# A change to a kernel

A Trainium2 kernel in raw Bass. Each change is traced through the code before it is run; then its result is given, and at the end why.

## The inputs

From the reference program:

~~~python
D_MODEL = 1024
BATCH = 1
SEQ = 256
DEPTH = 2
HEAD_DIM = 64
MOBA_HEADS = D_MODEL // (2 * HEAD_DIM)
NSA_HEADS = D_MODEL // (2 * HEAD_DIM)
NSA_KV_GROUPS = 2
NSA_HPG = NSA_HEADS // NSA_KV_GROUPS
MOBA_BLOCK = 256
MOBA_TOPK = 3
CMP_LEN = 32
CMP_STRIDE = 16
SLC_BLOCK = 64
SLC_TOPN = 16
WINDOW = 512
Q_CHUNK = 128
RMS_EPS = 1e-6
NEG = -1e9
FORCE_BONUS = 1e4
MOBA_W = MOBA_HEADS * HEAD_DIM
NSA_W = NSA_HEADS * HEAD_DIM
KV_W = NSA_KV_GROUPS * HEAD_DIM
SPLITS = [MOBA_W] * 4 + [NSA_W] + [KV_W] * 6 + [3 * NSA_HEADS] + [NSA_W]
D_IN = sum(SPLITS)
GRID_W = 64
NA_HEADS = 16
NA_HEAD_DIM = D_MODEL // NA_HEADS
NA_WIN_H = 8
NA_WIN_W = 16
MLA_HEADS = 16
MLA_Q_LORA = D_MODEL // 4
MLA_KV_LORA = D_MODEL // 8
MLA_NOPE = 64
MLA_ROPE = 32
MLA_V = 64
ROPE_THETA = 10000.0
Q_BLOCK = 128
FFN_DIM = 2816
N_EXPERTS = 8
TOP_K = 2
EXPERT_DIM = 1792
NORM_EPS = 1e-6
_drawn_inputs = setup_inputs
def setup_inputs(seed=0):
    out = dict(first_inputs(seed))
    for name, value in second_inputs(seed + 1).items():
        if name != "x":
            out[name + "_2"] = value
    return out
def setup_inputs(seed=0):
    import zlib
    import numpy as np
    out = dict(_drawn_inputs(seed))
    spreads = {}
    factors = {'pe_k': 8.0,
     'na_rpb_2': 8.0,
     'mla_q_norm_2': 8.0,
     'mla_kv_norm_2': 8.0,
     'final_norm_2': 5.639}
    for name, (base, spread) in spreads.items():
        noise = np.random.default_rng([zlib.crc32(name.encode()), seed]).standard_normal(out[name].shape)
        drawn = base * np.exp(spread * noise) if base else spread * noise
        out[name] = __import__('jax').numpy.asarray(drawn.astype(out[name].dtype))
    for name, factor in factors.items():
        out[name] = (out[name] * factor).astype(out[name].dtype)
    return out
~~~

## The kernel

This version passes the check below. Parts that the changes do not touch are left out, as marked.

~~~python
from contextlib import ExitStack
import numpy as np
import concourse.bass as bass
from concourse import mybir
F32 = mybir.dt.float32
F32R = mybir.dt.float32r
ALU = mybir.AluOpType
ACT = mybir.ActivationFunctionType
AX_X = mybir.AxisListType.X
P = 128
D = 1024
S = 256
# ... lines 13 to 16 left out
RAW = 8
# ... lines 18 to 29 left out
EXPERTS = [f"moe{i}" for i in range(NEXP)]
PHASES = ["pre", "lay0", "lay1", "na", "ffn", "mla", "rt", "go"] + EXPERTS + ["more", "end"]
MORE = 2 * S // (P + 1)
ROUNDS = NEXP + MORE
REPS = {"more": MORE}
KIND = {"lay0": "lay", "lay1": "lay", **{p: "moe" for p in EXPERTS}}
LAY_FEAT = (0, 1, 4, 5)
LAY_PAIRS = 24
LAY_TICKS = LAY_PAIRS + 1
LAY_FILL = [(1, 2) if i % 4 == 3 and i < 16 else (1, 1) for i in range(18)] + [(0, 0)] * (LAY_TICKS - 18)
LAY_ADA = {1: 0, 4: 1, 9: 2, 10: 3, 12: 4, 15: 5}
LAY_OUT = {19: 2, 20: 2, 21: 2, 22: 2}
LAY_STEP = {0: ("w", 8), 1: ("ada", 1, 0), 2: ("ada", 1, 1), 3: ("w", 9), 4: ("ada", 2, 0), 5: ("w", 10), 6: ("ada", 3, 0),
            7: ("w", 11), 8: ("ada", 3, 1), 9: ("ada", 4, 0), 10: ("w", 13), 11: ("ada", 5, 0), 12: ("w", 14),
            13: ("ada", 5, 1), 14: ("w", 15), 16: ("w", 16), 18: ("w", 17), 20: ("w", 18), 23: ("w", 19)}
def lay_steps_before(tick):
    pieces = sum(a + b for a, b in LAY_FILL[:tick])
    out = sum(n for t, n in LAY_OUT.items() if t < tick)
    return 6 + pieces // 4 + (out >= 6) + (out >= 8)
def lay_slots_before(tick):
    return min(lay_steps_before(tick), 16) // 2
NA_PAIRS = 16
NA_TICKS = NA_PAIRS + 1
# ... lines 53 to 59 stand in the diff
MLA_FILL = (0, 1, 2, 3, 5)
MLA_ADA = {8: 10, 9: 11}
MLA_OUT = {8: 1, 9: 1, 10: 1, 11: 1, 12: 1, 13: 1, 15: 2, 16: 2}
def ada_steps(j):
    return [("ada", j, 0), ("ada", j, 1)]
def layer_steps(gates):
    place = [(6, 0, 0), (7, 0, 1), (8, 1, 0), (8, 1, 1), (9, 2, 0), (10, 2, 1), (10, 3, 0), (11, 3, 1),
             (12, 4, 0), (13, 4, 1), (13, 5, 0), (14, 5, 1)]
    if not gates:
        place[0:2] = [(3, 0, 0), (4, 0, 1)]
    out = []
    for n in range(20):
        out.append(("w", n))
        if gates and n in (2, 3, 4, 5):
            out.append(("ada", 4 + (n - 2) // 2, n % 2))
        out += [("ada", j + 6 * gates, half) for after, j, half in place if after == n]
    return out
def na_steps():
    halves = dict(zip(range(2, 14), (x for j in range(6) for x in ada_steps(j))))
    out = []
    for n in range(16):
        out.append(("w", n))
        if n in halves:
            out.append(halves[n])
# ... lines 84 to 106 stand in the diff
SPLITS = {p: sum(x[0] == "w" for x in STEPS[p]) for p in PHASES}
PARTS = {p: [x[1] for x in STEPS[p] if x[0] == "ada" and x[2] == 0] for p in PHASES}
NSTEPS = sum(len(STEPS[p]) * REPS.get(p, 1) for p in PHASES if p != "more")
def ffn_up(s):
    return 0 if s == 0 else 3 * s - 1
def ffn_down(s):
    return 3 * s + 4 if s < FFN_SLOTS - 1 else 3 * FFN_SLOTS - 1
def moe_up(s):
    return 2 * s if s < MOE_LAG else 3 * s - MOE_LAG
def moe_down(s):
    return min(3 * s + 2 * MOE_LAG + 2, 2 * MOE_SLOTS + s)
STEP_OF_SPLIT = {p: [i for i, x in enumerate(STEPS[p]) if x[0] == "w"] for p in PHASES}
def looped_places(size, n):
    body = {8: [1, 2, 3, 4, 5], 4: [0, 1, 2, 3, 0, 1, 2, 0, 3, 1, 0, 2, 3]}[size]
    out = list(range(size)) + body + list(range(size))
# ... lines 122 to 128 stand in the diff
    if wider:
        owner.update({size: ("x", -1), size + 1: ("turned", -1), size + 2: ("turned", -1), size + 3: ("turned", -1)})
    totals = {}
    for p in PHASES:
        n, reps = lengths[p], REPS.get(p, 1)
        if wider and p == EXPERTS[0]:
            turn, q = wider(turn[q:] + turn[:q]), 0
        if p == "more":
            turn, q = [r for r in turn[q:] + turn[:q] if r < size], 0
        order = looped_places(size, n) if reps > 1 else range(n)
        place[p], need[p] = [turn[(q + i) % len(turn)] for i in order], [None] * n
        for _ in range(reps):
            here = dict(totals)
            for i in range(n):
                last = owner[place[p][i]]
                if last is not None:
                    k = (last[0], last[1] + 1 - here.get(last[0], 0))
# ... lines 146 to 148 left out
                owner[place[p][i]] = (name, here.get(name, 0) + j)
            for name, n_ in (("raw_used", len(STEPS[p])), ("split_used", SPLITS[p])):
                totals[name] = totals.get(name, 0) + n_
        q = (q + n) % len(turn)
    return place, need
def raw_released(p, i):
    if STEPS[p][i][0] == "w":
        return "split_used", STEPS[p][i][1]
    return "raw_used", i
RAW_AT, RAW_NEED = ring_plan(RAW, {p: len(STEPS[p]) for p in PHASES}, raw_released, widened)
SPL_AT, SPL_NEED = ring_plan(SPL, SPLITS, lambda p, i: ("split_used", i))
COUNTS = {
    "ab": {"lay": 1, "na": 1, "ffn": 1, "mla": 2},
    "act": {"ffn": 22},
    "act_hi": {"ffn": 22, "moe": 7, "more": 7},
    "act_lo": {"moe": 7, "more": 7},
    "act_tok": {"moe": 7, "more": 7},
    "act_turned": {"moe": 7, "more": 7},
    "ada_sum": {"pre": 4, "lay0": 8, "lay1": 6, "na": 6, "ffn": 10, "mla": 2},
# ... lines 168 to 170 left out
    "bank3": {"pre": 4, "lay0": 8, "lay1": 6, "na": 6, "ffn": 10, "mla": 5},
# ... lines 172 to 175 left out
    "brow": {"pre": 1, "lay": 1, "na": 1, "ffn": 2},
# ... lines 177 to 181 left out
    "chosen": {"rt": 1},
    "ck_in": {"lay": 1},
    "clogits": {"lay": 1},
    "cmp1": {"lay": 1},
    "cmp2": {"lay": 1},
    "cmp_act": {"lay": 1},
    "cmp_kv": {"lay": 3},
    "cmp_tanh": {"lay": 1},
    "cmp_u": {"lay": 1},
    "cn": {"mla": 2},
    "consts": {"pre": 2},
    "counted": {"go": 1},
    "cout": {"lay": 2},
    "cout_used": {"lay": 2},
    "cprobs": {"lay": 2},
    "cprobs_t": {"lay": 1},
    "cpt": {"lay": 1},
    "cs_tanh": {"pre": 1},
# ... lines 200 to 206 stand in the diff
    "g_tanh": {"lay": 1},
    "gg": {"lay": 1},
    "gpost": {"lay": 1},
    "h": {"lay": 8, "na": 8, "ffn": 4, "mla": 8},
    "h_hi": {"lay": 8, "na": 8, "ffn": 4, "mla": 8},
    "hb": {"lay": 2, "na": 2, "ffn": 2, "mla": 2},
    "hb_act": {"lay": 4, "na": 4, "ffn": 4, "mla": 4},
    "hi": {"lay": 20, "na": 16, "ffn": 33, "mla": 9, "moe": 21, "more": 21},
    "k_sum": {"mla": 2},
    "kk": {"lay": 1},
    "kr": {"mla": 2},
    "kr_set": {"mla": 2},
    "lc_in": {"pre": 1},
    "logits": {"lay": 48, "na": 32, "mla": 16},
    "mc": {"mla": 1},
    "mean_sq": {"lay": 3, "mla": 4, "rt": 2, "end": 3},
    "mean_x": {"lay0": 2, "lay1": 3, "na": 3, "ffn": 3, "mla": 3},
    "o_used": {"lay": 6, "na": 4, "mla": 4},
    "out_half": {"ffn": 1},
    "out_m0": {"lay": 1, "na": 1, "ffn": 1, "mla": 1},
    "over": {"go": 1},
    "par_in": {"pre": 1},
    "probs": {"lay": 48, "na": 32, "mla": 32},
    "probs_t": {"lay": 24, "na": 16, "mla": 16},
    "pt": {"lay": 24, "na": 16, "mla": 16},
# ... lines 232 to 238 stand in the diff
    "router": {"mla": 1, "rt": 1},
    "row_of": {"end": 1},
    "row_w": {"end": 1},
    "rows_set": {"mla": 3},
    "rp_in0": {"na": 2},
    "rp_in1": {"na": 2},
    "rp_in2": {"na": 2},
    "rp_in3": {"na": 2},
    "rstd": {"lay": 2, "mla": 2, "rt": 2, "end": 2},
    "rstd_x": {"lay": 2, "na": 2, "ffn": 2, "mla": 2},
    "rwb": {"mla": 1},
    "saved": {"moe": 1, "more": 1},
    "saved_last": {"end": 1},
    "scores": {"lay": 24, "na": 16, "mla": 16},
    "sel": {"go": 2},
    "split_used": {"pre": 4, "lay": 20, "na": 16, "ffn": 33, "mla": 9, "moe": 21, "more": 21},
    "sq": {"lay": 3, "mla": 4, "rt": 2, "end": 3},
    "sq_x": {"lay0": 2, "lay1": 3, "na": 3, "ffn": 3, "mla": 3},
    "stored": {"end": 3},
    "tanh": {"ffn": 22, "moe": 7, "more": 7},
    "token_of": {"go": 1},
    "token_r": {"go": 1},
    "tokens": {"go": 1},
# ... lines 262 to 264 left out
    "x": {"pre": 2, "lay": 2, "na": 2, "ffn": 2, "mla": 2},
    "x_f": {"go": 1, "moe": 2, "more": 2},
    "x_f_dve": {"go": 1},
    "x_half": {"lay": 1, "na": 1, "ffn": 1, "mla": 1},
    "x_hi": {"go": 2, "moe": 2, "more": 2},
    "x_in": {"pre": 1},
    "x_in_rows": {"moe": 1, "more": 1},
    "x_kept": {"rt": 2},
    "x_picked": {"go": 2},
    "x_last": {"end": 3},
    "x_lo": {"go": 2, "moe": 2, "more": 2},
    "x_t": {"mla": 2, "rt": 2},
    "x_t_sb": {"mla": 2, "rt": 2},
    "x_turned": {"moe": 1, "more": 1},
    "xn": {"lay": 2, "na": 2, "ffn": 2, "mla": 2, "rt": 2},
    "y": {"pre": 1, "lay": 4},
# ... lines 281 to 284 left out
    "y_sb": {"moe": 1, "more": 1},
# ... lines 286 to 288 left out
    "zeros": {"pre": 2},
    "zeros_na": {"na": 2},
}
COUNTS.update({f"raw_in{r}": {p: RAW_AT[p].count(r) for p in PHASES} for r in range(RAW + MORE_RAW)})
class Signals:
# ... lines 294 to 299 left out
    def value(self, name, phase, rep, k):
        c = COUNTS.get(name, {})
        of = lambda p: c.get(p, c.get(KIND.get(p), 0))
        base = 0
        for p in PHASES:
            if p == phase:
                break
            base += of(p) * REPS.get(p, 1)
        per = of(phase)
        return base + k + (rep * per if per else 0)
class Count:
    def __init__(self, signals):
        self.sg = signals
        self.phase, self.rep = "pre", 0
        self.own, self.kept = {}, {}
    def enter(self, phase, rep=0):
        self.phase, self.rep = phase, rep
        self.own = self.kept[phase] = {}
    def resume(self, phase):
        self.phase, self.rep, self.own = phase, 0, self.kept[phase]
    def at(self, name, k, unit=1):
        v = self.sg.value(name, self.phase, self.rep, k)
        assert not isinstance(v, int) or v > 0, (name, self.phase, k, v)
        return self.sg.sem(name), v * unit
    def inc(self, name, unit=1):
        d = self.sg.made.setdefault(name, {})
        if not (isinstance(self.rep, int) and self.rep):
            d[self.phase] = d.get(self.phase, 0) + 1
        self.own[name] = self.own.get(name, 0) + 1
# ... lines 329 to 331 left out
def build(nc, dram):
    ctx = ExitStack()
    with ctx:
        at = [nc.sbuf_base + (-nc.sbuf_base) % 64]
# ... lines 336 to 342 left out
        raw = sb("raw", [P, RAW, STEP])
        wh = sb("w_hi", [P, SPL, STEP], F32R)
        wl = nc.alloc_sbuf_tensor_at("w_lo", [P, RAW, STEP], F32R, offset=at[0] - 4 * RAW * STEP - 4 * SPL * STEP)
# ... lines 346 to 429 left out
        raws, wls = ([raw[:, r, :] for r in range(RAW)], [wl[:, r, :] for r in range(RAW)])
# ... lines 431 to 441 left out
        row_no, before, token = rc[:, 0:S], rc[:, S:S + P], rc[:, S + P:S + P + MT]
# ... lines 443 to 466 left out
        def own_rows(phase):
            odd = phase in EXPERTS and EXPERTS.index(phase) % 2
            return slice(P, 2 * P) if odd else slice(0, P)
        def next_rows(phase):
            return own_rows(EXPERTS[EXPERTS.index(phase) + 1] if phase in EXPERTS[:-1] else "more")
# ... lines 472 to 538 left out
        def lay_pairs():
            out = []
            for gi, (b, m) in enumerate([(b, m) for b in ("sel", "win", "moba") for m in range(2)]):
# ... lines 542 to 573 left out
        def _(sp):
            e = Count(sg)
            def stream(phase, rep, base, stride):
                for i in range(len(STEPS[phase])):
# ... lines 578 to 582 left out
                    if phase == "pre" and i == 3:
                        sp.dma_start(x[:], dram["x"]).then_inc(*e.inc("x_in", 16))
                    if phase == "pre" and i == len(STEPS[phase]) - 1:
# ... lines 586 to 588 left out
            for p in PHASES[:PHASES.index("more")]:
                if p == "pre":
                    e.enter(p)
                    sp.dma_start(par[:], dram["par"]).then_inc(*e.inc("par_in", 16))
                if p == "moe0":
                    first = base
                if p != "pre":
                    e.enter(p)
                stream(p, 0, base, 0)
                base += len(STEPS[p])
            sp.wait_ge(*e.at("over", 0))
            count = overfull(sp)
            with sp.Fori(0, MORE) as rep:
                e.enter("more", rep)
                with sp.If(count > rep):
                    which = sp.value_load(over[0:1, bass.ds(rep + 1, 1)], min_val=0, max_val=NEXP - 1)
                    stream("more", which, first, len(STEPS["more"]))
            e.enter("end")
            for i, (m, cols) in enumerate(((0, slice(0, D)), (1, slice(0, 512)), (1, slice(512, D)))):
# ... lines 608 to 611 left out
        def _(pool):
            g = nc.gpsimd
            e = Count(sg)
            e.enter("pre")
# ... lines 616 to 651 left out
            e.enter("lay0")
            for m in range(MT):
                rstd(m + 1, [(m, m + 1, D)], "sq_x", "rstd_x", "mean_x")
            for block, following in (("lay0", "lay1"), ("lay1", "na")):
# ... lines 656 to 671 left out
            e.enter("rt")
            for m in range(MT):
                rstd(m + 1, [(m, m + 1, D)])
            e.enter("go")
# ... lines 676 to 686 left out
            for j, p in enumerate(EXPERTS):
# ... lines 688 to 699 left out
            for j in range(MORE):
                e.enter("more", j)
# ... lines 702 to 711 left out
            for m in range(MT):
                for i, dst in enumerate((ya, yb)):
# ... lines 714 to 720 left out
        def _(pe):
# ... lines 722 to 727 left out
            def arrived(n):
                pe.wait_ge(*e.at("raw_used", STEP_OF_SPLIT[e.phase][n] + 1))
# ... lines 730 to 734 left out
            def bank_free(b):
                if used.get(b, 0):
                    pe.wait_ge(*e.at(f"bank{b}", used.get(b, 0)))
                used[b] = used.get(b, 0) + 1
# ... lines 739 to 756 left out
            def feat_pieces(n, banks, order=(0, 1, 2, 3), fresh=False):
                for kh in range(2):
                    w = arrived(n + kh)
                    for ks in ((0, 1), (2, 3)) if fresh else ((0, 1, 2, 3),):
                        if fresh:
                            pe.wait_ge(*e.at("h", 2 * kh + ks[-1] // 2 + 1))
                        for i, f in enumerate(order):
                            b = banks[i // 2]
                            if kh == 0 and ks[0] == 0 and i % 2 == 0:
                                bank_free(b)
                            for k in ks:
                                kt = kh * 4 + k
                                lhs = [a[:, k * 512 + f * P:k * 512 + (f + 1) * P] for a in w]
                                last = mm3(PS[:, b, (i % 2) * S:(i % 2 + 1) * S], lhs, (hh[:, kt, :], hl[:, kt, :]),
                                           kt == 0 and i % 2 == 0, kt == KT - 1)
                            if i == 3 and ks[-1] == 3:
                                last.then_inc(*e.inc("split_used"))
                            yield
            def tok_slot(n, banks, width, first=True, fresh=False):
                for _ in tok_pieces(n, banks, width, first, fresh):
                    pass
            def feat_slot(n, banks, order=(0, 1, 2, 3), fresh=False):
# ... lines 779 to 785 stand in the diff
                    for c in range(4):
                        last = t.matmul(PS[:, 3, c:c + 1], a[:, c * P:(c + 1) * P], ones[:, 0:1],
                                        start=True, stop=True)
                else:
                    if j % 6 == 4:
                        pe.wait_ge(*e.at("brow", 0 if e.phase == "mla" else j // 6 + (e.phase != "lay0"), 16))
                    t.matmul(PS[:, 3, :], ones[:], a, start=True, stop=False)
                    c = (j % 6 - 4) * 512
                    last = t.matmul(PS[:, 3, :], ones[0:1, :], brow[0:1, c:c + 512], start=False, stop=True)
                last.then_inc(*e.inc("ada_sum"))
            def turn(src, banks_free=4, first=0, second=0, bank=0):
                def part(b, m):
                    for k in range(2):
                        kt = 2 * b + k
                        c = (k * 2 + m) * P
                        last = t.transpose(PS[:, 4 + b, c:c + P], src[:, m, kt * P:(kt + 1) * P], ident)
# ... lines 802 to 812 left out
            def layer(l):
                e.resume("lay0") if l == 0 else e.enter("lay1")
# ... lines 815 to 875 left out
                def values(i):
# ... lines 877 to 881 left out
                    for a, h in enumerate(u["heads"]):
# ... lines 883 to 926 left out
                if l == 1:
                    turn(xn_l, first=4)
# ... lines 929 to 931 left out
                if l == 0:
                    ada(4)
                tok_slot(4, LAY_BANK[4:6], 280)
                if l == 0:
                    ada(5)
# ... lines 937 to 941 left out
                for i in range(LAY_TICKS):
# ... lines 943 to 950 left out
                    if i == 0:
                        if l == 0:
                            pe.wait_ge(*e.at("bank3", 2))
                        cmp1()
                    if i in (2, 5):
                        pe.wait_ge(*e.at("bank3", used[3]))
# ... lines 957 to 966 left out
                    if i in LAY_ADA and i != 4:
                        ada(unit + LAY_ADA[i])
# ... lines 969 to 976 left out
                    for _ in range(LAY_OUT.get(i, 0) // 2):
# ... lines 978 to 980 left out
                    if i == 4:
                        pe.wait_ge(*e.at("clogits", 1))
                        ada(unit + LAY_ADA[i])
# ... lines 984 to 987 left out
                    for _ in range(LAY_OUT.get(i, 0) // 2):
# ... lines 989 to 1001 left out
            def ffn():
                def down(s):
                    w = arrived(ffn_down(s))
                    pe.wait_ge(*e.at("act", 2 * (s + 1)))
                    ends = s == FFN_SLOTS - 1
                    order = ([(k, m, c) for k in range(2) for m in range(MT) for c in range(2)] if not ends else
                             [(k, 0, c) for k in range(2) for c in range(2)] +
                             [(k, 1, c) for c in range(2) for k in range(2)])
                    for k, m, c in order:
                        lhs = [a[:, s % 2, k, m * P:(m + 1) * P] for a in (ah, al)]
                        rhs = [a[:, k * D + c * 512:k * D + (c + 1) * 512] for a in w]
                        last = mm3(PS[:, 4 + 2 * m + c, :], lhs, rhs, s == 0 and k == 0, ends and k == 1)
                        if ends and (k, m, c) == (1, 0, 1):
                            last.then_inc(*e.inc("out_m0"))
                        if ends and (k, m, c) == (1, 1, 0):
                            last.then_inc(*e.inc("out_half"))
                    last.then_inc(*e.inc("split_used"))
# ... lines 1019 to 1025 stand in the diff
                pe.wait_ge(*e.at("x_in_rows", k, 16))
                for kt in range(KT):
                    last = t.transpose(PS[:, 6 + kt // 4, (kt % 4) * P:(kt % 4 + 1) * P],
                                       xt[:, kt * P:(kt + 1) * P], ident)
                last.then_inc(*e.inc("x_turned"))
            def expert(first=False):
                def up(s):
                    for kh in range(2):
                        if s == 0:
                            pe.wait_ge(*e.at("x_lo", kh - 1))
                        w = arrived(moe_up(s) + kh)
                        for k in range(4):
                            kt = kh * 4 + k
                            last = mm3(PS[:, s % 2, :], (hh[:, kt, own_rows(e.phase)], hl[:, kt, own_rows(e.phase)]),
                                       [a[:, k * 512:(k + 1) * 512] for a in w], kt == 0, kt == KT - 1)
                        last.then_inc(*e.inc("split_used"))
# ... lines 1042 to 1062 left out
                for s in range(2, MOE_SLOTS):
# ... lines 1064 to 1067 left out
                    if first and s == 3:
                        e.resume("go")
# ... lines 1070 to 1072 left out
                        e.resume("moe0")
# ... lines 1074 to 1085 left out
            def experts():
                e.enter("go")
# ... lines 1088 to 1107 left out
                e.enter("moe0")
# ... lines 1109 to 1113 left out
                with pe.Fori(0, MORE) as rep:
                    e.enter("more", rep)
# ... lines 1116 to 1119 left out
            e.enter("pre")
            pe.wait_ge(*e.at("par_in", 1, 16))
            pe.wait_ge(*e.at("consts", 2))
            for j in range(2):
                ada(j)
            e.enter("lay0")
            turn(xn_l)
            e.resume("pre")
            for j in range(2, 4):
                ada(j)
            for l in range(2):
                layer(l)
            def neighbourhood():
# ... lines 1133 to 1182 left out
                            yield
                def out_sums():
                    pe.wait_ge(*e.at("h", 5))
                    for c in range(2):
                        yield from out_piece(0, 0, c)
                    pe.wait_ge(*e.at("h", 6))
                    yield from out_piece(0, 1, 0)
                    pe.wait_ge(*e.at("h", 7))
                    for c in range(2):
                        yield from out_piece(1, 0, c)
                    yield from out_piece(0, 1, 1)
                    pe.wait_ge(*e.at("h", 8))
                    for c in range(2):
                        yield from out_piece(1, 1, c)
                turn(xn_n, first=4)
# ... lines 1198 to 1205 stand in the diff
                    next(fill)
                for b in LAY_BANK[1:6]:
                    pe.wait_ge(*e.at(f"bank{b}", 1))
                scores(0)
                for i in range(NA_TICKS):
                    if i == 7:
                        for q in (6, 7, 8, 9):
                            pe.wait_ge(*e.at(f"bank{LAY_BANK[q]}", lay_uses(q)))
                    if i == 10:
                        for q in (10, 11):
                            pe.wait_ge(*e.at(f"bank{LAY_BANK[q]}", lay_uses(q)))
# ... lines 1217 to 1223 stand in the diff
                    if i == 13:
                        pe.wait_ge(*e.at("h", 6))
# ... lines 1226 to 1232 stand in the diff
                        turn_o(2, 3)
                    if i >= 3 and NAPAIRS[i - 2]["first"]:
                        values(i - 2)
                    for _ in range(NA_FILL[i][0]):
                        next(fill)
                    for _ in range(NA_OUT.get(i, 0) // 2):
                        next(out)
                    if i < NA_PAIRS:
                        turn_probs(i)
                    for _ in range(NA_FILL[i][1]):
                        next(fill)
                    for _ in range(NA_OUT.get(i, 0) - NA_OUT.get(i, 0) // 2):
                        next(out)
                    if i == 1 or i >= 1 and not NAPAIRS[i - 1]["first"]:
                        values(i - 1)
# ... lines 1248 to 1254 left out
            turn(xn_f, second=4, bank=0)
# ... lines 1256 to 1270 left out
            def latent():
# ... lines 1272 to 1299 left out
                def k_sums(half, banks):
                    w = arrived(3)
                    for i, b in enumerate(banks):
# ... lines 1303 to 1308 left out
                def v_sums(half, banks):
                    w = arrived(3)
                    for m, b in enumerate(banks):
# ... lines 1312 to 1381 left out
                turn(xn_m, 2)
# ... lines 1383 to 1402 left out
                for i in range(MLA_TICKS):
# ... lines 1404 to 1412 left out
                    if i == 14:
                        pe.wait_ge(*e.at("bank3", used[3]))
# ... lines 1415 to 1419 left out
                    for _ in range(MLA_OUT.get(i, 0) // 2):
# ... lines 1421 to 1423 left out
                    if i in MLA_ADA:
                        ada(MLA_ADA[i])
                    for _ in range(MLA_OUT.get(i, 0) - MLA_OUT.get(i, 0) // 2):
# ... lines 1427 to 1443 left out
            e.enter("rt")
# ... lines 1445 to 1451 left out
        def _(act):
# ... lines 1453 to 1476 left out
            def squares_end(xn):
                for i, (m, cols, col) in enumerate(((0, slice(0, D), 0), (1, slice(0, 512), 1), (1, slice(512, D), 6))):
# ... lines 1479 to 1496 left out
                def hi(b):
                    a.activation(hh[:, 2 * b:2 * b + 2, :], hb[:, (2 * b) % 4:(2 * b) % 4 + 2, :],
                                 ACT.Copy).then_inc(*e.inc("h_hi"))
                act.wait_ge(*e.at("ab", 1))
                scaled(1)
                act.wait_ge(*e.at("hb", 1))
                hi(0)
                act.wait_ge(*e.at("hb_act", 2))
                hi(1)
                scaled(3)
                act.wait_ge(*e.at("hb", 2))
                hi(2)
                act.wait_ge(*e.at("hb_act", 4))
                hi(3)
                hi_to(LEAD)
# ... lines 1512 to 1518 stand in the diff
                else:
                    ins = a.activation(gate[buf][:, (j6 - 4) * 512:(j6 - 3) * 512], PS[:, 3, :], ACT.Copy)
                ins.then_inc(*e.inc("bank3"))
            def summed(n):
                act.wait_ge(*e.at("split_used", n + 2))
            def ffn():
                for s in range(FFN_SLOTS):
                    n = ffn_up(s)
                    hi_to(n + 2 + LEAD)
                    summed(n)
                    for f in range(2):
                        q = 2 * s + f
                        if q >= 4:
                            act.wait_ge(*e.at("act", q - 3))
                        a.activation(hb[:, q % 4, :], PS[:, gbank(q), 0:S], ACT.Tanh,
                                     scale=0.5).then_inc(*e.inc("tanh"))
                    for f in range(2):
                        q = 2 * s + f
                        act.wait_ge(*e.at(f"bank{gbank(q)}", uses_to(q)))
                        if s >= 2:
                            act.wait_ge(*e.at("split_used", ffn_down(s - 2) + 1))
                        a.activation(ah[:, s % 2, f, :], hb[:, q % 4, :], ACT.Copy).then_inc(*e.inc("act_hi"))
# ... lines 1541 to 1547 stand in the diff
                square(xn_m, 0)
            def x_f(i):
                act.wait_ge(*e.at("x_turned", 1))
                act.wait_ge(*e.at("x_lo", 0))
                for kt in range(4 * i, 4 * i + 4):
                    ins = a.activation(xg[:, kt, :], PS[:, 6 + i, (kt % 4) * P:(kt % 4 + 1) * P], ACT.Identity,
                                       scale=ab[:, 0, kt:kt + 1], bias=ab[:, 1, kt:kt + 1])
                ins.then_inc(*e.inc("x_f"))
            def x_hi():
                for i in range(2):
                    act.wait_ge(*e.at("x_f", i + 1))
                    a.activation(hh[:, 4 * i:4 * i + 4, next_rows(e.phase)], xg[:, 4 * i:4 * i + 4, :],
                                 ACT.Copy).then_inc(*e.inc("x_hi"))
            def keep_rows(block, name="y_sb"):
                for c in range(2):
                    ins = a.activation(ysb[:, c * 512:(c + 1) * 512], PS[:, 4 + c, :], ACT.Copy)
# ... lines 1564 to 1566 left out
            def expert(block):
# ... lines 1568 to 1571 left out
                turned = 5 if e.phase == "moe0" else 4
                for s in range(MOE_SLOTS):
# ... lines 1574 to 1585 left out
                    if s == turned + 1 and e.phase != "more":
                        x_hi()
                act.wait_ge(*e.at("saved", 1, 16))
                if e.phase == "more":
# ... lines 1590 to 1592 left out
            def experts():
                e.enter("go")
# ... lines 1595 to 1601 left out
                for i, name in enumerate(("x_f", "x_f_dve")):
# ... lines 1603 to 1605 left out
                e.resume("moe0")
                expert(0)
                for i, p in enumerate(EXPERTS[1:]):
# ... lines 1609 to 1614 left out
                with act.Fori(0, MORE) as rep:
                    e.enter("more", rep)
# ... lines 1617 to 1627 left out
            e.enter("pre")
# ... lines 1629 to 1633 left out
            ada_out(0, 1)
            act.wait_ge(*e.at("x_in", 1, 16))
            e.enter("lay0")
# ... lines 1637 to 1640 left out
            e.resume("pre")
            ada_out(1, 1)
            e.resume("lay0")
            hi_to(1)
            e.resume("pre")
            ada_out(2, 1)
            e.resume("lay0")
            hi_to(2)
            e.resume("pre")
            ada_out(3, 1)
            e.resume("lay0")
            def layer(l):
                unit = 6 if l == 0 else 0
                if l == 1:
                    e.resume("lay1")
# ... lines 1656 to 1705 left out
                def exp(i):
                    u = PAIRS[i]
                    n = u["nk"]
                    for k, h in enumerate(u["heads"]):
# ... lines 1710 to 1729 left out
                if l == 0:
                    ada_out(4, 1)
# ... lines 1732 to 1738 left out
                if l == 0:
                    ada_out(5, 1)
                    get_brow(1)
                exp(0)
                for i in range(LAY_TICKS):
# ... lines 1744 to 1767 left out
                    if i in LAY_ADA:
                        ada_out(unit + LAY_ADA[i], 1)
# ... lines 1770 to 1780 left out
                following, xn = (("lay1", xn_l), ("na", xn_n))[l]
                start(following)
                e.resume(f"lay{l}")
                for c, col in enumerate((3, 7)):
# ... lines 1785 to 1793 left out
            def neighbourhood():
# ... lines 1795 to 1828 left out
                        part = lgp[:, i % 3, k * S:(k + 1) * S]
                        a.activation(part, part, ACT.Exp, bias=mn(c), scale=-1.0,
                                     accum_out=sm(c)).then_inc(*e.inc("probs"))
                def copy_pt(i):
                    act.wait_ge(*e.at("probs_t", i + 1))
                    if i >= 2:
                        act.wait_ge(*e.at("pv", i - 1))
                    a.activation(ptn[:, i % 2, :], PS[:, PS_PT, :], ACT.Copy).then_inc(*e.inc("pt"))
                def hi_part(n, half, m, bank):
                    act.wait_ge(*e.at("turned", 4 + n))
                    act.wait_ge(*e.at("split_used", 12))
                    a.activation(hh[:, 4 * half:4 * half + 4, m * P:(m + 1) * P],
                                 PS[:, bank, :].rearrange("p (k s) -> p k s", k=4), ACT.Copy).then_inc(*e.inc("h_hi"))
                hi_to(5)
                slot(0)
# ... lines 1844 to 1851 stand in the diff
                        exp(i + 1)
                    if i < NA_PAIRS:
                        copy_pt(i)
                    for s in range(max(na_steps_before(i) // 2, 3), na_steps_before(i + 1) // 2):
                        slot(s)
                    if i in NA_ADA:
                        ada_out(NA_ADA[i], 0)
                    if 3 <= i < 7:
                        j = i - 3
                        act.wait_ge(*e.at("logits", 2 * (5 + j)))
                        act.dma_start(rp[:, j], dram["rp"][:, 4 + j]).then_inc(*e.inc(f"rp_in{j}", 16))
                    if i == 8:
                        hi_part(1, 0, 0, 3)
                    if i == 11:
                        hi_part(2, 0, 1, 3)
# ... lines 1867 to 1877 left out
            def latent():
# ... lines 1879 to 1885 left out
                for m in range(MT):
# ... lines 1887 to 1890 left out
                    for i, (c0, c1) in enumerate(((0, 256), (256, 384))):
# ... lines 1892 to 1904 left out
                def keys(half, banks):
                    act.wait_ge(*e.at("k_sum", half + 1))
                    for i, b in enumerate(banks):
# ... lines 1908 to 1913 left out
                def rows(half, banks):
                    for m, b in enumerate(banks):
# ... lines 1916 to 1940 left out
                for i in range(MLA_TICKS):
# ... lines 1942 to 1953 left out
                    if i in MLA_ADA:
                        ada_out(MLA_ADA[i], 2)
# ... lines 1956 to 1964 left out
            def routing():
                e.enter("rt")
# ... lines 1967 to 1983 left out
                e.enter("moe0")
# ... lines 1985 to 1990 left out
                e.resume("rt")
                normed(0)
                e.resume("moe0")
                hi_to(2)
                e.resume("rt")
# ... lines 1996 to 2001 left out
                e.resume("moe0")
# ... lines 2003 to 2007 left out
        def _(dve):
# ... lines 2009 to 2015 left out
            def raw_to(n):
                ph = e.phase
                for i in range(done[0], min(n, len(STEPS[ph]))):
                    step, r = STEPS[ph][i], RAW_AT[ph][i]
                    if step[0] == "w":
                        s = SPL_AT[ph][step[1]]
                        dve.wait_ge(*e.at("hi", step[1] + 1))
                        v.tensor_tensor(wls[r], raws[r], wh[:, s, :].bitcast(F32),
                                        ALU.subtract).then_inc(*e.inc("raw_used"))
                        dve.wait_ge(*e.last("raw_used"))
                    elif step[0] == "ada":
                        _, j, kh = step
                        dve.wait_ge(*e.at(f"raw_in{r}", sum(q == r for q in RAW_AT[ph][:i + 1]), 16))
                        dst = acc[:, j % 2, :]
                        if kh == 0:
                            q = PARTS[ph].index(j)
                            if q >= 2:
                                dve.wait_ge(*e.at("ada_sum", q - 1))
                        c = cs[:, 0 if ph in ("pre", "lay0") else 1, :]
                        for k in range(4):
                            kt = kh * 4 + k
                            w = raw[:, r, k * 512:(k + 1) * 512]
                            if kt == 0:
                                ins = v.tensor_scalar(dst, w, c[:, kt:kt + 1], None, ALU.mult)
                            else:
                                ins = v.scalar_tensor_tensor(out=dst, in0=w, scalar=c[:, kt:kt + 1], in1=dst,
                                                             op0=ALU.mult, op1=ALU.add)
                            if k < 3:
                                link(ins)
                            else:
                                ins.then_inc(*e.inc("raw_used"))
                                dve.wait_ge(*e.last("raw_used"))
                    done[0] = i + 1
            def split_to(n):
                ph = e.phase
                n = min(n, SPLITS[ph])
                raw_to(STEP_OF_SPLIT[ph][n - 1] + 1)
# ... lines 2053 to 2067 left out
            def norm(xn, wa, wb):
                if e.phase != "lay0":
# ... lines 2070 to 2091 left out
            def make_ab(buf, bcol, gpre=None):
                dve.wait_ge(*e.at("bank3", 0))
# ... lines 2094 to 2113 left out
            def ffn():
# ... lines 2115 to 2136 left out
                raw_to(999)
# ... lines 2138 to 2149 left out
            def other_tokens():
                e.resume("go")
# ... lines 2152 to 2154 left out
                e.resume("moe0")
            def weights():
                e.resume("go")
                dve.wait_ge(*e.at("rexp", 1))
                e.resume("moe0")
# ... lines 2160 to 2164 left out
            def expert(first=False):
# ... lines 2166 to 2187 left out
                if e.phase == "more":
# ... lines 2189 to 2191 left out
            def experts():
                e.enter("go")
# ... lines 2194 to 2233 left out
                e.resume("moe0")
# ... lines 2235 to 2240 left out
                with dve.Fori(0, MORE) as rep:
                    start("more", rep)
# ... lines 2243 to 2245 left out
            def place_rows():
# ... lines 2247 to 2266 left out
                for i, r in enumerate((first, second)):
# ... lines 2268 to 2274 left out
            e.enter("pre")
# ... lines 2276 to 2280 left out
            raw_to(5)
            e.enter("lay0")
            for m in range(MT):
                normed(xn_l, m)
            e.resume("pre")
            raw_to(99)
            def layer(l):
                if l == 0:
                    e.resume("lay0")
                    done[0] = 0
                else:
                    e.resume("lay1")
# ... lines 2293 to 2296 left out
                def gate_post():
                    if l == 0:
                        dve.wait_ge(*e.at("bank3", 2))
# ... lines 2300 to 2302 left out
                def steps_to(kind, n, half=None):
                    step = ("w", n) if kind == "w" else ("ada", n + 6 * (l == 0), half)
                    raw_to(STEPS[e.phase].index(step) + 1)
                def logits(i):
# ... lines 2307 to 2312 left out
                    for k, h in enumerate(u["heads"]):
# ... lines 2314 to 2486 left out
                raw_to(999)
# ... lines 2488 to 2496 left out
                following, xn = (("lay1", xn_l), ("na", xn_n))[l]
                hand_on(following)
                halves = [slice(c * 512, (c + 1) * 512) for c in range(2)]
                for c in range(2):
                    dve.wait_ge(*e.at("split_used", 19 + c))
                    dve.wait_ge(*e.at("sq", 2 + c))
                    link(v.tensor_tensor(scaled_y[:, 1, halves[c]], PS[:, PS_OUT[1] + c, :], gate[0][:, halves[c]],
                                         ALU.mult))
                dve.wait_ge(*e.at("rstd", 2))
                for c, name in enumerate(("x_half", "x")):
                    v.scalar_tensor_tensor(out=x[:, 1, halves[c]], in0=scaled_y[:, 1, halves[c]],
                                           scalar=st[:, s_rs + 3:s_rs + 4], in1=x[:, 1, halves[c]],
# ... lines 2509 to 2584 left out
            def latent():
# ... lines 2586 to 2677 left out
                logits(0)
                for i in range(MLA_TICKS):
                    if i + 1 < NA_PAIRS:
                        logits(i + 1)
                    if i >= 5 and i % 4 == 1:
                        finish((i - 5) // 4)
                    if i == 7:
                        lo_part(1, 0, 0, 0)
                    if i == 11:
                        lo_part(2, 0, 1, 2)
                    if i == 14:
                        lo_part(3, 1, 0, 3)
                    if i in MLA_FILL[1:]:
                        queries(1, MLA_FILL.index(i) - 1)
                    if i == 1:
# ... lines 2693 to 2700 stand in the diff
                        split_to(9)
                finish(3)
                lo_part(4, 1, 1, 5)
                dve.wait_ge(*e.at("out_m0", 1))
                link(v.tensor_tensor(scaled_y[:, 0, :], PS[:, 0:2, :].rearrange("p a b -> p (a b)"),
                                     gate[1][:], ALU.mult))
                v.tensor_tensor(x[:, 0, :], x[:, 0, :], scaled_y[:, 0, :], ALU.add).then_inc(*e.inc("x"))
                dve.wait_ge(*e.last("x"))
                start("moe0")
                split_to(1)
                e.resume("mla")
                dve.wait_ge(*e.at("split_used", 9))
                for c in range(2):
                    half = slice(c * 512, (c + 1) * 512)
                    link(v.tensor_tensor(scaled_y[:, 1, half], PS[:, 2 + c, :], gate[1][:, half], ALU.mult))
# ... lines 2716 to 2719 left out
            e.enter("rt")
            e.resume("moe0")
            split_to(2)
            e.resume("rt")
# ... lines 2724 to 2751 left out
            dve.wait_ge(*e.at("bank3", 0))
# ... lines 2753 to 2820 left out
def kernel(**inputs):
# ... lines 2822 to 2835 left out
    def halves(w):
        return [ktiles(w[:512]), ktiles(w[512:])]
    def emit(phase, splits, ada):
        for step in STEPS[phase]:
            if step[0] == "w":
                put(splits[step[1]])
            else:
                u, j = divmod(step[1], 6)
                put(halves(ada[u][:, j * 512:(j + 1) * 512])[step[2]])
# ... lines 2845 to 2850 left out
    def mlp_blocks(gu, down, slots, lag):
# ... lines 2852 to 2854 left out
        out = list(halves(ups[0]))
        for s in range(1, slots):
            out += halves(ups[s])
# ... lines 2858 to 2860 left out
    emit("pre", [], units[0:1])
    nsa = np.concatenate([np.arange(h * HD, (h + 1) * HD) for j in range(4) for h in (j, 4 + j)])
    cks = []
    for l in range(2):
# ... lines 2865 to 2870 left out
        blocks = [b for s in slots for b in halves(s)]
        out = [halves(a["w_out"][l][:, c:c + 512]) for c in (0, 512)]
# ... lines 2873 to 2877 left out
    out = [halves(wo[:, c:c + 512]) for c in (0, 512)]
    emit("na", [b for s in slots for b in halves(s)] + [out[c][half] for half in range(2) for c in range(2)], [units[3]])
# ... lines 2880 to 2889 left out
    out = [halves(wo[:, c:c + 512]) for c in (0, 512)]
    emit("mla", halves(down) + [
# ... lines 2892 to 2944 left out
~~~

## The check

Each version is built for the chip and then run in the instruction-level simulator with its race detector on. The run must end, and the outputs must be finite and agree with the reference within bounds. A version can fail by a data race, a semaphore race, a deadlock, NaN or inf, wrong values, a read of memory that it has not written, or a refusal by the build. The simulator fills memory that was never written with NaN and refuses most reads of bytes that still belong to an earlier tile.

## Change 1, to the kernel above

~~~diff
--- before.py
+++ after.py
@@ -53,7 +53,7 @@
 NA_AHEAD = 2
 NA_FILL = [(1, 2)] * 6 + [(1, 1)] * 2 + [(0, 0)] * (NA_TICKS - 8)
 NA_OUT = {9: 1, 10: 1, 11: 1, 12: 1, 13: 1, 14: 1, 15: 2, 16: 2}
-NA_ADA = {1: 1, 4: 2, 6: 3, 10: 4, 13: 5}
+NA_ADA = {1: 2, 4: 3, 6: 4, 10: 5}
 def na_steps_before(tick):
     return 6 + (NA_AHEAD + sum(a + b for a, b in NA_FILL[:tick])) // 4
 MLA_TICKS = NA_TICKS
@@ -84,23 +84,24 @@
     return out
 def ffn_steps():
     out, n = [], 0
+    halves = [x for j in range(12) for x in ada_steps(j)]
     for s in range(FFN_SLOTS):
         out += [("w", n), ("w", n + 1)]
         n += 2
         if s >= 1:
-            out += ada_steps(s - 1) + [("w", n)]
+            k = 3 if 6 <= s < 10 else 2
+            out += halves[:k] + [("w", n)]
+            halves = halves[k:]
             n += 1
     return out + [("w", n)]
-def mla_steps():
-    out = [("w", n) for n in range(9)]
-    return out[:7] + ada_steps(10) + ada_steps(11) + out[7:]
+FFN_ADA = {**{s: (s - 1,) for s in range(1, 7)}, 7: (6, 7), 8: (8,), 9: (9,)}
 STEPS = {
     "pre": [x for j in range(4) for x in ada_steps(j)],
     "lay0": layer_steps(True),
     "lay1": layer_steps(False),
     "na": na_steps(),
     "ffn": ffn_steps(),
-    "mla": mla_steps(),
+    "mla": [("w", n) for n in range(9)],
 }
 STEPS.update({p: [("w", i) for i in range(3 * MOE_SLOTS)] for p in EXPERTS + ["more"]})
 STEPS = {p: STEPS.get(p, []) for p in PHASES}
@@ -122,7 +123,7 @@
     assert len(out) == n
     return out
 def widened(turn):
-    return turn[2:6] + [RAW + 2, RAW + 3, RAW + 1] + turn[0:2] + turn[6:8] + [RAW]
+    return turn[0:4] + [RAW + 2, RAW + 3, RAW + 1] + turn[4:8] + [RAW]
 def ring_plan(size, lengths, released, wider=None):
     place, need, turn, q = {}, {}, list(range(size)), 0
     owner = {r: None for r in range(size)}
@@ -200,7 +201,7 @@
     "cscores": {"lay": 1},
     "down_m0": {"mla": 1},
     "downs_done": {"end": 1},
-    "dve": {"pre": 26, "lay0": 94, "lay1": 82, "na": 47, "ffn": 89, "mla": 41, "rt": 10, "go": 23, "moe0": 11, "moe1": 7, "moe2": 7, "moe3": 7, "moe4": 7, "moe5": 7, "moe6": 7, "moe7": 7, "more": 7},
+    "dve": {"pre": 26, "lay0": 94, "lay1": 82, "na": 47, "ffn": 101, "mla": 29, "rt": 10, "go": 23, "moe0": 11, "moe1": 7, "moe2": 7, "moe3": 7, "moe4": 7, "moe5": 7, "moe6": 7, "moe7": 7, "more": 7},
     "dve_end": {"end": 22},
     "final": {"end": 3},
     "fnorm": {"rt": 1},
@@ -232,7 +233,7 @@
     "pv": {"lay": 24, "na": 16, "mla": 16},
     "q_sum": {"mla": 6},
     "ranked": {"go": 1},
-    "raw_used": {"pre": 8, "lay0": 36, "lay1": 32, "na": 28, "ffn": 53, "mla": 13, "moe": 21, "more": 21},
+    "raw_used": {"pre": 8, "lay0": 36, "lay1": 32, "na": 28, "ffn": 57, "mla": 9, "moe": 21, "more": 21},
     "rc": {"rt": 1},
     "rexp": {"go": 1},
     "rmax": {"go": 1},
@@ -779,7 +780,10 @@
                 for _ in feat_pieces(n, banks, order, fresh):
                     pass
             def ada(j):
-                pe.wait_ge(*e.at("raw_used", [i for i, s in enumerate(STEPS[e.phase]) if s == ("ada", j, 1)][0] + 1))
+                if e.phase == "mla":
+                    pe.wait_ge(*e.at("raw_used", 0))
+                else:
+                    pe.wait_ge(*e.at("raw_used", STEPS[e.phase].index(("ada", j, 1)) + 1))
                 bank_free(3)
                 a = acc[:, j % 2, :]
                 if j % 6 < 4:
@@ -1019,7 +1023,8 @@
                 for s in range(FFN_SLOTS):
                     feat_slot(ffn_up(s), (gbank(2 * s), gbank(2 * s + 1)), (0, 2, 1, 3), fresh=s == 0)
                     if s >= 1:
-                        ada(s - 1)
+                        for j in FFN_ADA.get(s, ()):
+                            ada(j)
                         down(s - 1)
                 down(FFN_SLOTS - 1)
             def turn_tokens(k):
@@ -1198,8 +1203,9 @@
                 keep_warm(2, 0)
                 tok_slot(0, LAY_BANK[0:2], 512, fresh=True)
                 feat_slot(2, LAY_BANK[2:4])
+                ada(0)
                 feat_slot(4, LAY_BANK[4:6])
-                ada(0)
+                ada(1)
                 keep_warm(3, 4)
                 fill, out = projections(), out_sums()
                 for _ in range(NA_AHEAD):
@@ -1217,7 +1223,7 @@
                     if i + 1 < NA_PAIRS:
                         scores(i + 1)
                     if i == 8:
-                        pe.wait_ge(*e.at("bank3", 4))
+                        pe.wait_ge(*e.at("bank3", 5))
                         turn_o(0, 3)
                     if i == 10:
                         pe.wait_ge(*e.at("h", 5))
@@ -1226,7 +1232,7 @@
                     if i in NA_ADA:
                         ada(NA_ADA[i])
                     if i == 11:
-                        pe.wait_ge(*e.at("bank3", 5))
+                        pe.wait_ge(*e.at("bank3", 6))
                         turn_o(1, 3)
                     if i == 14:
                         pe.wait_ge(*e.at("bank3", 6))
@@ -1512,7 +1518,7 @@
             def get_brow(unit):
                 act.dma_start(brow[:], dram["brow"][unit]).then_inc(*e.inc("brow", 16))
             def ada_out(j, buf):
-                act.wait_ge(*e.at("ada_sum", PARTS[e.phase].index(j) + 1))
+                act.wait_ge(*e.at("ada_sum", (j - 10 if e.phase == "mla" else PARTS[e.phase].index(j)) + 1))
                 j6 = j % 6
                 if j6 < 4:
                     ins = a.activation(modc[:, buf, j6 * 4:j6 * 4 + 4], PS[:, 3, 0:4], ACT.Copy)
@@ -1541,7 +1547,8 @@
                     if s >= 1:
                         if s == 7:
                             get_brow(5)
-                        ada_out(s - 1, 1 if s - 1 < 6 else 2)
+                        for j in FFN_ADA.get(s, ()):
+                            ada_out(j, 1 if j < 6 else 2)
                         hi_to(ffn_down(s - 1) + 1 + LEAD)
                 hi_to(SPLITS["ffn"])
                 start("mla")
@@ -1844,8 +1851,9 @@
                 hi_to(7)
                 slot(1)
                 hi_to(9)
+                ada_out(0, 0)
                 slot(2)
-                ada_out(0, 0)
+                ada_out(1, 0)
                 exp(0)
                 for i in range(NA_TICKS):
                     if i + 1 < NA_PAIRS:
@@ -2693,8 +2701,6 @@
                         split_to(6)
                     if i == 2:
                         split_to(7)
-                    if i in (3, 4, 5, 6):
-                        raw_to(STEPS["mla"].index(("ada", 10 + (i - 3) // 2, (i - 3) % 2)) + 1)
                     if i == 7:
                         split_to(8)
                     if i == 14:
~~~

### Trace

1. Hunks in order.
   - `NA_ADA` runs parts 2,3,4,5 at ticks 1,4,6,10 (bank 3, `acc`, `modc`/`gate` buffer 0).
   - `ffn_steps` streams all 12 parts, `mla_steps` goes, and `FFN_ADA` is new.
   - `widened` gets a different slot order.
   - `dve` becomes ffn 101, mla 29. `raw_used` becomes ffn 57, mla 9.
   - PE `ada` in mla waits for `raw_used` 0.
   - PE ffn loops over `FFN_ADA`.
   - PE na has `ada(0)` after slot 2 and `ada(1)` after slot 4. Its bank3 waits become 5 and 6.
   - ACT `ada_out` uses `j - 10` in mla, follows `FFN_ADA` in ffn, and is reordered in na.
   - DVE loses the `raw_to` calls of mla ticks 3 to 6.

2. Counts. In ffn, s=1..5 takes 2 halves each (10), s=6..9 takes 3 each (12), s=10 takes 2, so 24 halves. With 33 splits that is 57, and mla is 9. Each half has three `link` calls, so four moved halves move 12: 89+12=101 and 41-12=29. `ada_sum` is ffn 1 per s=1..6, 2 at s=7, 1 at s=8 and 9, so 10, with mla 2. That matches the unchanged tables, and `bank3` in ffn is also 10.

3. Are the halves streamed before PE asks? Group 6 finishes j=5 and half of 6, group 7 finishes 6 and 7, group 8 finishes 8 and half of 9, group 9 finishes 9 and 10, group 10 finishes 11. `FFN_ADA` asks for 5 at s=6, 6 and 7 at s=7, 8 at s=8, 9 at s=9. Each is complete in its own group, ahead of that group's down split.

4. Is `acc[:, j % 2, :]` overwritten too early? DVE waits for `ada_sum` q-1 at q>=2. For j=9 that is 8, which is `ada(7)`. For j=10 it is 9, `ada(8)`. For j=11 it is 10, `ada(9)` at s=9. All lie within the ten ffn increments, so `acc` ends ffn with 10 in half 0 and 11 in half 1, and the mla stream writes neither.

5. Can s=7 form a cycle? PE runs `ada(6)`, then `ada(7)`, whose `bank_free(3)` needs ACT's `ada_out(6)`. ACT reaches that only after the act_hi copies of slot 7, which wait for `bank{gbank(q)}`. Tanh for q=14 needs `act` 11, slot 5. The copy needs `split_used` for `ffn_down(5)`=19, used at PE s=6. None of these needs `down(6)`, which stands behind `ada(7)`. DVE's j=7 needs `ada(5)`, at s=6.

6. The remaining way into a cycle is DVE taking j=9 half 0 (group 8, needs `ada(7)`) before its slot-7 gate. That half comes after w23 and w24 in the stream. ACT's highs before slot 7's tanh reach 20+2+LEAD. The value of LEAD and DVE's ffn body (2115 to 2136) are left out. Slot 7's gate needs only group 7's ups, and nothing printed makes DVE enter group 8 first. The raw ring is also fine: w23's slot is eight steps back, at j6 half 0, released by DVE. w24's is w19, used at s=6.

7. `brow` and gates. `get_brow(5)` is issued at s=7 before `ada_out(6)`, after `ada_out(5)` at s=6 has proved `ada(5)` finished. `ada(10)` in mla waits for `brow` 0 relative to mla, i.e. both ffn loads. ACT writes buffer 1 for j<6 and buffer 2 above, as the former `s - 1 < 6` did for the same j.

8. mla `ada`. `e.at("raw_used", 0)` is the sum through ffn, which includes j=11's last half, so PE reads finished `acc`. `raw_used` is incremented by DVE alone in order. `ada_out(10)` waits for `ada_sum` 1 and `ada_out(11)` for 2, though `PARTS["mla"]` is empty. `acc` must now survive ticks 0 to 9, and its allocation is left out; no printed line writes it there.

9. na start. Stream: j0 halves follow w2,w3, and j1 halves follow w4,w5. PE `ada(0)` after slot 2 needs only w3's follower, and `ada(1)` after slot 4 needs w5's. ACT does `ada_out(0,0)`, `slot(2)`, `ada_out(1,0)`. PE `ada(1)` waits for `ada_out(0)`, which precedes the slot it needs no longer. No reverse order appears.

10. na ticks. Part 2 follows w7 and is wanted at tick 1; ACT has already run `hi_to(9)`. Part 3 follows w9 at tick 4, part 4 follows w11 at tick 6, part 5 follows w13 at tick 10. `na_steps_before` gives 7, 8, 9, 11 at ticks 1, 2, 4, 6 and 12 at tick 8. Fill at tick 4 enters w10 (17 pieces), so part 3's halves must be done by then anyway. w11 is consumed in ticks 6 and 7, so part 4 depends on DVE running slightly ahead. The printed opening highs 5, 7, 9 before slots 0, 1, 2 run ahead by that pattern, but DVE's na schedule is left out. `ada(4)` also needs na's `brow` load by tick 6; that load's place is not printed.

11. Bank 3 in na. Before tick 8 there are parts 0 to 4: five evacuations, and the wait is 5. At tick 10 `h` 5 precedes `ada(5)`, protecting the transposed values. `turn_o(1,3)` at tick 11 waits for 6, so `ada_out(5)` has read the bank. Tick 13 still waits for `h` 6, and tick 14's wait for 6 is met. Per the Trainium skill's PSUM page, two engines must not touch one bank and quadrant at once, and these waits keep them apart. ACT's `ada_out(5)` at tick 10 precedes `hi_part(2, 0, 1, 3)` at tick 11.

12. `widened`. The total before moe0 was 8+36+32+28+53+13=170 and is now 8+36+32+28+57+9=170, so q=2 and the rotated turn is 2..7,0,1. The old order took 4..7 first because they held the mla ada halves. Now the last eight steps are w1..w8, oldest first in 2,3,4,5. The extra slots keep positions 4, 5, 6 and 11 with the same owners, and `RAW_NEED` is derived from the plan. All twelve slots appear once, and `more` filters to eight.

13. Weighing. The printed counts, buffers and waits agree. The riskiest new access is mla's PE read of both `acc` halves, closed by the `raw_used` wait through ffn and by `ada_sum` 9 and 10 guarding the writes. What stays open is a deadlock from left-out DVE schedules at na ticks 4 to 10 or ffn slot 7. The forecast is a pass.

Verdict before the run: it passes the check (chance of passing: 77 in 100).

### Result

The version passed the check. It also gave the right result on a Trainium2 chip.

## Why change 1 passed

A near version failed with a data race:

~~~text
RaceCondition: Single-core race (core 0)
READ(modc_61) without proper synchronization with prior op WRITE(modc_61) which is DVE instruction #930, but this READ is only synchronized with DVE instructions through #929.
Prior Instruction I-14471 : DVE TensorTensor wait:S[bank3]>=34 out=[dt.float32@modc_61_set+16:[[48, 128], [1, 16]]] in=[dt.float32@modc_61_set+16:[[48, 128], [1, 16]], dt.float32@par_59_set+656:[[771, 128], [1, 16]]] op=AluOpType.add  update:S[dve]++1
[cut]
~~~

From that version to this one:

~~~diff
--- before.py
+++ after.py
@@ -202,5 +202,5 @@
     "down_m0": {"mla": 1},
     "downs_done": {"end": 1},
-    "dve": {"pre": 26, "lay0": 94, "lay1": 82, "na": 47, "ffn": 89, "mla": 41, "rt": 10, "go": 23, "moe0": 11, "moe1": 7, "moe2": 7, "moe3": 7, "moe4": 7, "moe5": 7, "moe6": 7, "moe7": 7, "more": 7},
+    "dve": {"pre": 26, "lay0": 94, "lay1": 82, "na": 47, "ffn": 101, "mla": 29, "rt": 10, "go": 23, "moe0": 11, "moe1": 7, "moe2": 7, "moe3": 7, "moe4": 7, "moe5": 7, "moe6": 7, "moe7": 7, "more": 7},
     "dve_end": {"end": 22},
     "final": {"end": 3},
~~~

The easiest place to break is the table that turns a relative wait into an absolute one. `value` adds the counts of all earlier phases, so moved increments must also move in `COUNTS`. Four halves leave `mla_steps` for `ffn_steps`. `raw_to` links three instructions per half, so twelve `dve` increments change phase: `"ffn": 101, "mla": 29` is right, and the sum stays 130.

The near version kept 89 and 41. Every `dve` wait placed in mla was then 12 too low and could be met by earlier increments. The message fits mla's start: `bank3` through ffn is 4+8+6+6+10=34, the value in `wait:S[bank3]>=34`. DVE #930 writes `modc_61`, and a read is ordered only through #929. The reading instruction is cut off. It is likely the next DVE operation of mla's modulation work, because the body of `make_ab` is left out. With 101 counted for ffn, the base of an mla `dve` wait is 26+94+82+47+101=350 instead of 338, and such a wait covers #930. The message and the code's own count decide this.

The moved data is also guarded. In mla PE's `ada` waits for `e.at("raw_used", 0)`, the total through ffn's 57. DVE's `ada_sum` q-1 wait for parts 10 and 11 is 9 and 10, so parts 8 and 9 have left their `acc` halves. The removed `raw_to` calls leave no mla stream write to `acc`.

The trace in hindsight. The forecast was right. Step 2 decided it: it derived 101 and 29 from twelve moved links, exactly the line in which the near version differs, though it did not say that a stale count lowers every later mla wait. Steps 4 and 8 closed the reuse of `acc`. Steps 6, 8 and 10 rested on left-out lines: the value of LEAD, the ffn and na DVE schedules, the `acc` allocation and the place of na's `brow` load. The passing run settles those doubts for the simulator, and the chip's right result shows no hang there.

To carry over. When work that increments a semaphore moves between phases and waits are built from per-phase counts, recount each increment it carries, internal links included, and update both phases. An unchanged total hides waits that are too low in the later phase.
